# A change to a kernel

A Trainium2 kernel in raw Bass. Each change is traced through the code before it is run; then its result is given, and at the end why.

## The inputs

From the reference program:

~~~python
D_MODEL = 1024
BATCH = 1
SEQ = 256
DEPTH = 2
N_META = 16
ATT_BLOCK = 128
ATT_HEADS = 16
ATT_HEAD_DIM = 64
DN_HEADS = 8
DN_HEAD_DIM = 128
DN_CONV = 4
DN_CHUNK = 64
FFN_DIM = 2816
FFN_CONV = 3
N_ATTN_LAYERS = (DEPTH + 1) // 2
N_DN_LAYERS = DEPTH // 2
ATT_HD = ATT_HEADS * ATT_HEAD_DIM
DN_HD = DN_HEADS * DN_HEAD_DIM
ATT_IN = 4 * ATT_HD + ATT_HEADS
DN_IN = 4 * DN_HD + 2 * DN_HEADS
EPS = 1e-6
NEG = -1e30
N_A = DEPTH // 2
N_B = DEPTH - N_A
H_A = 16
NOPE_A = 64
ROPE_A = 32
V_A = 64
Q_LORA = 768
KV_LORA = 256
WIDTH_A = H_A * V_A
QBLOCK = 128
H_B = 16
HD_B = 64
WIDTH_B = H_B * HD_B
MOBA_BLOCK = 256
MOBA_TOPK = 3
QCHUNK = 8
THETA = 10000.0
LN_EPS = 1e-5
RMS_EPS = 1e-6
ALPHA = (2 * DEPTH) ** 0.25
BETA = (8 * DEPTH) ** (-0.25)
_drawn_inputs = setup_inputs
def setup_inputs(seed=0):
    out = dict(first_inputs(seed))
    for name, value in second_inputs(seed + 1).items():
        if name != "x":
            out[name + "_2"] = value
    return out
def setup_inputs(seed=0):
    import zlib
    import numpy as np
    out = dict(_drawn_inputs(seed))
    spreads = {}
    factors = {'mla_q_norm_2': 8.0, 'mla_kv_norm_2': 8.0}
    for name, (base, spread) in spreads.items():
        noise = np.random.default_rng([zlib.crc32(name.encode()), seed]).standard_normal(out[name].shape)
        drawn = base * np.exp(spread * noise) if base else spread * noise
        out[name] = __import__('jax').numpy.asarray(drawn.astype(out[name].dtype))
    for name, factor in factors.items():
        out[name] = (out[name] * factor).astype(out[name].dtype)
    return out
~~~

## The kernel

This version passes the check below. Parts that the changes do not touch are left out, as marked.

~~~python
from contextlib import ExitStack
import numpy as np
import concourse.bass as bass
from concourse import mybir
F32 = mybir.dt.float32
F32R = mybir.dt.float32r
ALU = mybir.AluOpType
ACT = mybir.ActivationFunctionType
AX = mybir.AxisListType.X
P = 128
D = 1024
KT = D // P
META = 16
SEQ = 256
T = META + SEQ
# ... lines 16 to 19 left out
DNH = 8
C = 96
NC = 3
TP = C * NC
PAD = TP - T
SLOTS = 3
LEVELS = 7
ROWS = 40
CHUNK = 8 * P
GROUPS, ROW = 4, 32
# ... lines 30 to 37 left out
def tables():
    t = {}
    t["ident"] = np.eye(P)
    t["ones"] = np.ones((P, P))
    t["head_ones"] = np.kron(np.eye(2), np.ones((64, 64)))
# ... lines 43 to 45 left out
    t["own_head_a"] = np.kron(np.array([[1.0], [0.0], [1.0]] + [[0.0]] * 5), np.eye(16))
    t["rms_eps"] = np.full((P, 1), RMS_EPS)
    t["rms_eps_row"] = np.full((P, 1), RMS_EPS * ROW * ROW)
    t["ln_eps_row"] = np.full((P, 1), LN_EPS * ROW * ROW)
    def rot(dim, copies):
# ... lines 51 to 54 left out
        return np.kron(np.eye(copies), m)
# ... lines 56 to 73 left out
    j, i = np.arange(C)[:, None], np.arange(C)[None, :]
    t["later"] = np.where(i >= j, 0.0, NEG)
    lev = [((j // (2 * b) == i // (2 * b)) & (i % (2 * b) < b) & (j % (2 * b) >= b)) * 1.0
           for b in (1 << n for n in range(1, LEVELS))]
    t["levels"] = np.concatenate(lev, 1)
# ... lines 79 to 89 stand in the diff
    return t
def table_columns():
    at, where = 0, {}
    for name, a in tables().items():
        where[name] = (a.shape[0], at, a.shape[1])
        at += a.shape[1]
    return where, at
PARAMS = [("mix_pre", 2 * KT), ("mix_post", 2 * KT), ("ffn_pre", 2 * KT), ("ffn_post", 2 * KT),
          ("q_gain", 1), ("k_gain", 1), ("b_forget", 1), ("a_log", 1), ("dt_bias", 1), ("o_gain", 1),
# ... lines 99 to 101 left out
    at, where = 0, {}
# ... lines 103 to 109 left out
STREAM = [("w_forget", "s16", 1), ("w_attn", "attn", PAIRS), ("w_attn_out", "out", 2), ("w_up0", "up", FT // 2),
          ("w_down0", "down", KT), ("w_beta_a", "s64", 1), ("w_dn", "attn", DNH), ("w_dn_out", "out", 2),
# ... lines 112 to 126 left out
        before = self.base + self.n
# ... lines 128 to 132 left out
def wait(eng, sem, value):
    if not isinstance(value, int) or value > 0:
        eng.wait_ge(sem, value)
def build(nc, x, table, params, w, out):
    tcol, tw = table_columns()
    pcol, pw = param_columns()
    unit0, at = {}, 0
# ... lines 140 to 143 left out
    with ctx:
        def sb(name, shape, rows=P):
            return ctx.enter_context(nc.sbuf_tensor(name, [rows, *shape], F32))
        def sem(name):
            return ctx.enter_context(nc.semaphore(name))
        banks = ctx.enter_context(nc.psum_tensor("banks", [P, 8, 512], F32))
        bank = [banks[:, i, :] for i in range(8)]
# ... lines 151 to 154 left out
        ctx.enter_context(nc.sbuf_tensor("slab", [P, SLAB // 4 + 16], F32))
# ... lines 156 to 173 left out
        o_hi, o_lo = put_o("o_hi", [KT, T], dtype=F32R), put_o("o_lo", [KT, T], dtype=F32R)
        x_op, o_op = (x_hi, x_lo), (o_hi, o_lo)
        sq = sb("sq", [SLOTS, T])
        root = sb("root", [T])
        rstd = sb("rstd", [T])
# ... lines 179 to 182 left out
        def tb(name):
            rows, at, n = tcol[name]
            return tab[0:rows, at:at + n]
        def pr(name):
            at, n = pcol[name]
            return par[:, at:at + n]
        ident, ones, head_ones = tb("ident"), tb("ones"), tb("head_ones")
        eps = {"rms": tb("rms_eps"), "rms_row": tb("rms_eps_row"), "ln_row": tb("ln_eps_row")}
# ... lines 191 to 223 left out
        put.at = rest
# ... lines 225 to 248 left out
        put.at = 0
# ... lines 250 to 267 left out
        put_o.at = O_AT
# ... lines 269 to 272 left out
        put_o.at = inv_at
        inv_r = put_o("inv_r", [2, T], dtype=F32R)
        put_x.at = X_AT
# ... lines 276 to 280 left out
        o_gate = m
        neg_a = sb("neg_a", [1], 64)
        o_raw = kn_all
        dn = {n: sem("dn_" + n) for n in (
            "tap", "conv", "sq", "ssq", "root", "inv", "gate", "bq", "bk", "row", "diff", "kn", "qn", "vt", "vt_out",
            "kk", "qq", "kt", "kt_out", "dec", "erow", "at", "qk", "qd", "raw", "negexp", "fixed", "two", "rows", "bg", "bgt",
            "pair", "clear", "x", "x_out", "dd", "d", "t", "d_in", "ks", "r", "u", "u_out", "o", "o_out", "s_up", "s_new",
            "osq", "osum", "oroot", "ohi", "olo", "oinv", "onorm", "ospread", "zero", "pads", "bgt_out", "eg", "ot")}
# ... lines 289 to 295 left out
        def split_hi(act, name, u, q):
# ... lines 297 to 300 left out
            nc.scalar.activation(w_hi[:, q, 0:wd], raw[:, q, 0:wd], ACT.Copy).then_inc(hi_done, 1)
        def split_lo(dve, name, u, q):
            n, wd = chunk(name, u, q), chunk_width(name, q)
            dve.wait_ge(hi_done, n + 1)
            nc.vector.tensor_tensor(w_lo[:, q, 0:wd], raw[:, q, 0:wd], w_hi[:, q, 0:wd].bitcast(F32),
                                    ALU.subtract).then_inc(lo_done, 1)
# ... lines 307 to 348 left out
        FULL, TAIL, LAST = (0, T), (META - 4, T), (META, T)
        SPANS = {"pre0": FULL, "post0": FULL, "pre1": FULL, "post1": FULL, "pre2": FULL, "post2": TAIL, "pre3": TAIL, "post3": LAST,
# ... lines 351 to 361 left out
        def width(cols):
            return (cols[1] - cols[0]) // GROUPS
        def grouped(ap):
            return ap.rearrange("p (g t) -> p g t", g=GROUPS)
        def spread_of(cols):
            return banks[:, 4:8, SPREAD_AT:SPREAD_AT + width(cols)]
        def square(act, src, name, j, cols):
            n = sq0[name] + j
            wait(act, sq_used, n - SLOTS + 1)
            nc.scalar.activation(sq[:, n % SLOTS, cols[0]:cols[1]], src, ACT.Square).then_inc(sq_ready, 1)
        def sum_tile(pe, name, j, tiles, cols, static_j=None, where=7):
# ... lines 373 to 378 left out
            n_t = width(cols)
# ... lines 380 to 384 left out
        def spread_pe(pe, name):
            pe.wait_ge(inverse_done, root_no[name])
            n_t = SPANS[name][1] - SPANS[name][0]
# ... lines 388 to 393 left out
        def prime(act, name):
            n = PRIMES.index(name)
            wait(act, primed, n)
            nc.scalar.activation(prime_out[:], eps["rms"], ACT.Sqrt).then_inc(primed, 1)
        PRIMES = ["pre0", "post0", "post1", "post2", "post3", "lat_q", "var1", "var2"]
        def rms_root(act, name, count, cols, dst, where=7, e="rms_row"):
            act.wait_ge(sq_used, sq0[name] + dict(REDUCE)[name])
            n_t = width(cols)
            nc.scalar.activation(dst[:, 0:n_t], bank[where][:, 0:n_t], ACT.Sqrt,
                                 bias=eps[e], scale=float(ROW * ROW) / count).then_inc(root_done, 1)
        def invert_root(dve, name, cols, src, dst):
            dve.wait_ge(root_done, root_no[name])
            nc.vector.reciprocal(dst[:, 0:width(cols)], src[:, 0:width(cols)]).then_inc(inverse_done, 1)
            dve.wait_ge(spread_done, root_no[name])
        def pre_norm_act(act, name, cols, h_base, between=None):
# ... lines 409 to 417 left out
            rms_root(act, name, D, cols, root, where=3)
            x_split_act(act, m, cols, KT * int(name[3]), (xt_ready, KT * int(name[3])))
        def keep_clock(count):
            for _ in range(count):
                nc.tensor.matmul(bank[0][:, 0:2 * P], ones_r, fixed_r[:, 0:2 * P], start=True, stop=True)
# ... lines 423 to 425 left out
        def x_split_act(act, src, cols, base, ready):
            for j in range(KT):
                act.wait_ge(ready[0], ready[1] + j + 1)
                nc.scalar.activation(x_hi[:, j, cols[0]:cols[1]], src[:, j, cols[0]:cols[1]], ACT.Copy).then_inc(xh_ready, 1)
        def x_split_dve(dve, src, cols, base, j):
            dve.wait_ge(xh_ready, base + j + 1)
            nc.vector.tensor_tensor(x_lo[:, j, cols[0]:cols[1]], src[:, j, cols[0]:cols[1]],
                                    x_hi[:, j, cols[0]:cols[1]].bitcast(F32), ALU.subtract).then_inc(x_ready, 1)
        def pre_norm_dve(dve, st, name, gain, cols):
            invert_root(dve, name, cols, root, rstd)
            base = KT * int(name[3])
            for j in range(KT + 1):
                if j < KT:
                    nc.vector.scalar_tensor_tensor(grouped(m[:, j, cols[0]:cols[1]]), grouped(h[:, j, cols[0]:cols[1]]),
# ... lines 440 to 442 left out
        def post_norm_dve(dve, st, name, gain, cols):
            invert_root(dve, name, cols, root, rstd)
            c0, c1 = cols
            marks = []
            for j in range(KT + (4 if name == "post3" else 2)):
                if j < KT:
                    marks.append(st(nc.vector.scalar_tensor_tensor(
                        grouped(m[:, j, c0:c1]), grouped(m[:, j, c0:c1]), gain[:, j:j + 1], spread_of(cols), ALU.mult, ALU.mult)))
                if 2 <= j < KT + 2:
                    st.settle(marks[j - 2])
                    nc.vector.tensor_tensor(h[:, j - 2, c0:c1], h[:, j - 2, c0:c1], m[:, j - 2, c0:c1],
                                            ALU.add).then_inc(h_ready, 1)
                if name == "post3" and j >= 4:
                    x_split_dve(dve, h, cols, X_BASE["post3"], j - 4)
        def out_part(pe, wname, norm, src, cols, first_wait, mean, j, ks):
            c0, c1 = cols
            if ks[0] == 0:
                if j >= 4:
# ... lines 461 to 467 stand in the diff
                mm.then_inc(chunk_used, 1)
        def out_add(pe, wname, norm, cols, mean, j):
            c0, c1 = cols
            if not mean:
                sum_tile(pe, norm, j, KT, cols)
                return
            pe.wait_ge(z_ready, ZB[wname] + j + 1)
            mm = nc.tensor.matmul(bank[7][:, c0:c1], ones, m[:, j, c0:c1], start=j == 0, stop=j == KT - 1)
            if j == KT - 1:
                mm.then_inc(sum_done, 1)
        def tail_pe(pe, f, wname, norm, cols, mean):
            g = 8 * f + PAIRS
            def o_wait(pe_, k):
                pe_.wait_ge(o_ready, 8 * f + k + 1)
            def part(j, k0, k1):
                out_part(pe, wname, norm, o_op, cols, o_wait, mean, j, range(k0, k1))
            def add(j):
                out_add(pe, wname, norm, cols, mean, j)
# ... lines 486 to 500 left out
            add(0)
            part(4, 0, KT)
            add(1)
            add(2)
            part(5, 0, KT)
            add(3)
            add(4)
            part(6, 0, KT)
            add(5)
# ... lines 510 to 512 left out
        def out_pe(pe, wname, norm, src, src_tiles, cols, first_wait, mean=False):
            down = src_tiles == FT
            c0, c1 = cols
            def tile(j, jr):
                if not down:
                    out_part(pe, wname, norm, src, cols, first_wait, mean, j, range(KT))
                    return
                if jr >= 2 or not isinstance(j, int):
                    pe.wait_ge(z_ready if mean else sq_ready, (ZB[wname] if mean else sq0[norm]) + j - 1)
                k = 0
                for q in range(4):
                    weights_here(pe, wname, j, q)
                    for t_ in range(chunk_width(wname, q) // P):
                        if isinstance(j, int) and j == 0:
                            first_wait(pe, k)
                        mm = product(bank[4 + jr % 2][:, c0:c1], q, t_ * P, src, k, cols, k == 0, k == src_tiles - 1)
                        k += 1
                    mm.then_inc(chunk_used, 1)
            def add(j, static=None):
                if mean:
                    pe.wait_ge(z_ready, ZB[wname] + j + 1)
                    mm = nc.tensor.matmul(bank[7][:, c0:c1], ones, m[:, j, c0:c1], start=j == 0, stop=j == KT - 1)
                    if j == KT - 1:
                        mm.then_inc(sum_done, 1)
                else:
                    sum_tile(pe, norm, j, KT, cols, static_j=static)
            if down:
                tile(0, 0)
                tile(1, 1)
                add(0)
                with pe.Fori(1, KT // 2) as i:
                    for r in range(2):
                        tile(i * 2 + r, r)
                        add(i * 2 + (r - 1), static=(r - 1) % 2)
                add(KT - 1)
            else:
                for j in range(KT):
                    tile(j, j)
                    if j:
                        add(j - 1)
                add(KT - 1)
# ... lines 554 to 569 left out
        def out_act(act, wname, norm, cols):
            c0, c1 = cols
            split = out_splits(act, split_hi, wname)
            def tile(j, r):
# ... lines 574 to 577 left out
                nc.scalar.activation(m[:, j, c0:c1], dst[:, c0:c1], ACT.Copy).then_inc(m_ready, 1)
                n = j + sq0[norm]
                wait(act, sq_used, n - 1)
                nc.scalar.activation(sq[:, r, c0:c1], dst[:, c0:c1], ACT.Square).then_inc(sq_ready, 1)
# ... lines 582 to 607 left out
        def ln_dve(dve, st, wname, n_ln):
            split = out_splits(dve, split_lo, wname)
            c0, c1 = META, T
            for j in range(KT):
                dve.wait_ge(chunk_used, out_tile_done(wname, j))
                nc.vector.scalar_tensor_tensor(m[:, j, c0:c1], h[:, j, c0:c1], ALPHA, bank[j % 4][:, c0:c1],
                                               ALU.mult, ALU.add).then_inc(z_ready, 1)
# ... lines 615 to 619 left out
            for j in range(KT):
                nc.vector.tensor_tensor(m[:, j, c0:c1], m[:, j, c0:c1], root2[:, c0:c1],
                                        ALU.subtract).then_inc(m_ready, 1)
# ... lines 623 to 634 left out
        def ln_act(act, wname, n_ln):
# ... lines 636 to 645 left out
            for j in range(KT):
                act.wait_ge(ln_scaled, g0 + j + 1)
                bias = pr("ln_b")[:, g0 + j:g0 + j + 1]
                nc.scalar.activation(h[:, j, c0:c1], m[:, j, c0:c1], ACT.Identity, bias=bias).then_inc(h_ready, 1)
                if n_ln == 1:
                    nc.scalar.activation(x_hi[:, j, c0:c1], m[:, j, c0:c1], ACT.Identity, bias=bias).then_inc(xh_ready, 1)
# ... lines 652 to 668 left out
        def pe_project(pe, f, p, aw):
# ... lines 670 to 684 left out
            def queries():
                wait(pe, q_ready, g)
                feature("q", bank[0][:, 0:c1 - c0]).then_inc(chunk_used, 1)
            def keys():
                if f == 1:
                    feature("q1", bank[0][:, 256:512]).then_inc(chunk_used, 1)
                wait(pe, k_ready, g)
# ... lines 692 to 696 left out
            def sides():
# ... lines 698 to 706 left out
                else:
                    nc.tensor.matmul(bank[0][:, 0:n], tb("rot64"), q_raw[:, 0:n], start=True, stop=True).then_inc(q_side, 1)
                    pe.wait_ge(k_copied, copied)
                    nc.tensor.matmul(bank[1][:, 0:n], tb("rot64"), k_raw[:, 0:n], start=True, stop=True).then_inc(k_side, 1)
            def values():
                wait(pe, v_ready, g)
# ... lines 713 to 726 left out
            def gates(part=range(KT)):
                if 0 in part:
                    wait(pe, gate_ready, g)
# ... lines 730 to 742 left out
        def pe_scores(pe, f, p):
# ... lines 744 to 747 left out
            wait(pe, o_taken, g)
            wait(pe, pt_taken, 2 * g)
# ... lines 750 to 851 left out
        def attention_act(act, st, f):
# ... lines 853 to 911 left out
            def value_rows(p):
                if f != 1:
                    act.wait_ge(chunk_used, projected(f, p, "v"))
                    nc.scalar.activation(v_f[:, 0:n], bank[2][:, 0:n], ACT.Copy).then_inc(vf_ready, 1)
            def value_copy(p):
# ... lines 917 to 923 left out
                if f == 0:
                    nc.scalar.activation(v_s[0:META, 0, :], bank[2][0:META, 0:P], ACT.Copy)
                    nc.scalar.activation(v_s[:, 1:3, :], bank[2][:, P:3 * P], ACT.Copy).then_inc(v_ready, 1)
                else:
                    nc.scalar.activation(v_s[:, 0:2, :], bank[2][:, 0:2 * P], ACT.Copy).then_inc(v_ready, 1)
                act.wait_ge(chunk_used, projected(f, p, "g"))
                wait(act, gate_ready, g)
# ... lines 931 to 967 left out
        def attention_dve(dve, st, f):
# ... lines 969 to 972 left out
            def maxima(p):
# ... lines 974 to 976 left out
                for hh in range(2):
# ... lines 978 to 986 left out
                    nc.vector.tensor_tensor(s_m[:, hh, lo:hi], src[:, lo:hi], mask[:, lo:hi], ALU.add).then_inc(s_taken, 1)
# ... lines 988 to 993 left out
            def norm(p, which):
# ... lines 995 to 1005 left out
                if which == "q":
                    wait(dve, k_ready, g)
# ... lines 1008 to 1023 left out
                nc.vector.tensor_tensor(dst[rr, 0:n], dst[rr, 0:n], t_sin[rr, 0:n], ALU.add).then_inc(ready, 1)
            def norm_k(p):
                if f == 2:
# ... lines 1027 to 1031 left out
                    nc.vector.tensor_tensor(k_n[:, 0:n], k_n[:, 0:n], t_sin[:, 0:n], ALU.add).then_inc(k_ready, 1)
# ... lines 1033 to 1052 left out
            def outputs(p):
                g = p + 8 * f
                dve.wait_ge(o_done, g + 1)
                wait(dve, o_ready, g)
# ... lines 1057 to 1059 left out
            def outputs_lo(p):
                g = p + 8 * f
                dve.wait_ge(o_taken, g + 1)
                nc.vector.tensor_tensor(o_lo[:, p, c0:c1], o_tmp[:, 0:n], o_hi[:, p, c0:c1].bitcast(F32),
                                        ALU.subtract).then_inc(o_ready, 1)
            def gates(p):
                g = p + 8 * f
                dve.wait_ge(th_ready, g + 1)
                wait(dve, o_taken, g)
                if f == 0:
                    nc.vector.tensor_scalar(gate[:, 0:n], th[:, 0:n], 1.0, None, ALU.add).then_inc(gate_ready, 1)
# ... lines 1071 to 1132 left out
        def ffn_pe(pe, f):
# ... lines 1134 to 1152 left out
            def hid_wait(pe_, k):
                pe_.wait_ge(hid_ready, FT * f + k + 1)
            out_pe(pe, f"w_down{f}", f"post{2 * f + 1}", hid_op, FT, (0, T) if f == 0 else (META, T), hid_wait)
# ... lines 1156 to 1158 left out
        def ffn_act(act, st, f):
# ... lines 1160 to 1169 left out
            def rest(u, r):
# ... lines 1171 to 1176 left out
                nc.scalar.activation(hid_op[0][:, u * 2 + r, o0:T], hid[:, r, o0:T], ACT.Copy).then_inc(hid_hi_ready, 1)
# ... lines 1178 to 1186 left out
        def ffn_dve(dve, st, f):
            o0 = 0 if f == 0 else META
            def step(u, r):
# ... lines 1190 to 1192 left out
                for back in (1, 2):
                    lo = max(o0, back)
                    for half, y in ((0, g_y), (1, u_y)):
                        ins = nc.vector.scalar_tensor_tensor(y[:, r, lo:T], bank[2 * r + half][:, lo - back:T - back],
                                                             conv_w(f, j, half, 2 - back), y[:, r, lo:T], ALU.mult, ALU.add)
# ... lines 1198 to 1206 left out
                nc.vector.tensor_tensor(hid_op[1][:, j, o0:T], hid[:, r, o0:T], hid_op[0][:, j, o0:T].bitcast(F32),
                                        ALU.subtract).then_inc(hid_ready, 1)
# ... lines 1209 to 1215 left out
        def ffn_pool(pool, f):
# ... lines 1217 to 1220 left out
                    pool.wait_ge(gelu_done, g + 1)
                    if not (isinstance(u, int) and u == 0 and f == 0):
                        pool.wait_ge(hid_ready, g - 1)
                    nc.gpsimd.tensor_tensor(hid[:, r, o0:T], g_e[:, r, o0:T], u_y[:, r, o0:T], ALU.mult).then_inc(prod_ready, 1)
            unit(0)
# ... lines 1226 to 1231 stand in the diff
            def feature(d, which):
                weights_here(pe, "w_dn", d, which)
                dst = bank[3] if which == 3 else dn_bank(d, which)
                for k in range(KT):
                    mm = product(dst[:, 0:T], which, k * P, x_op, k, (0, T), k == 0, k == KT - 1)
                mm.then_inc(chunk_used, 1)
            def head_sum(d, which):
                pos = d + 32 * which
                pe.wait_ge(dn["sq"], 2 * d + which + 1)
                nc.tensor.matmul(bank[7][0:ROWS, 0:T], tb("one_of")[:, ROWS - pos:2 * ROWS - pos], (q_sq, k_sq)[which][:, 0:T],
# ... lines 1242 to 1251 left out
            def spread(h):
# ... lines 1253 to 1256 left out
                wait(pe, dn["qn"], h)
                wait(pe, dn["kn"], h)
                nc.tensor.matmul(bank[1][:, 0:T], sel_r[:, h, :], inv_r[:, 1, :], start=True, stop=True).then_inc(dn["bk"], 1)
                nc.tensor.matmul(bank[0][:, 0:T], sel_r[:, h, :], inv_r[:, 0, :], start=True, stop=True).then_inc(dn["bq"], 1)
                wait(pe, dn["dec"], h)
                gc_of = sum_gc_r[:, 0:C]
                nc.tensor.matmul(bank[5][0:C, 0:TP], gc_of, rows_d[:, h, :], start=True, stop=False)
                for c in range(NC):
                    cc = slice(c * C, (c + 1) * C)
                    nc.tensor.matmul(bank[5][0:C, cc], rows_d[:, h, cc], gc_neg_r[:], start=False, stop=False)
                nc.tensor.matmul(bank[5][0:C, 0:TP], ident_r[:], later_r[:], start=False, stop=True).then_inc(dn["diff"], 1)
                wait(pe, dn["erow"], h)
                nc.tensor.matmul(bank[4][:, 0:TP], sum_gc_r, rows_d[:, h, :], start=True, stop=True).then_inc(dn["row"], 1)
            def turn_values(h):
                wait(pe, dn["vt_out"], h)
# ... lines 1272 to 1276 left out
            def prepare(h):
                pe.wait_ge(dn["kn"], h + 1)
                wait(pe, dn["at"], h)
# ... lines 1280 to 1284 left out
                wait(pe, dn["qk"], h)
# ... lines 1286 to 1290 left out
                wait(pe, dn["kt_out"], NC * h)
# ... lines 1292 to 1315 left out
            def x_of(n):
                pe.wait_ge(dn["d_in"], n - DNH + 1)
                wait(pe, dn["x_out"], n - DNH - 1)
                for c in range(NC):
                    cc = slice(c * C, (c + 1) * C)
                    mm = nc.tensor.matmul(bank[n % 2][0:C, cc], a_tr[:, n % DNH, cc], d_in[:, n % DNH, cc], start=True, stop=True)
                mm.then_inc(dn["x"], 1)
            def update(n):
                pe.wait_ge(dn["x_out"], n - DNH + 1)
                pe.wait_ge(dn["d"], n - 1)
                for c in range(NC):
                    cc = slice(c * C, (c + 1) * C)
                    mm = nc.tensor.matmul(bank[2 + n % 2][0:C, cc], x_slot(n)[:, cc], d_tr[:, n % DNH, cc], start=True, stop=True)
                mm.then_inc(dn["dd"], 1)
            def turn(n):
                pe.wait_ge(dn["d"], n + 1)
                wait(pe, dn["d_in"], n - 1)
                for c in range(NC):
                    cc = slice(c * C, (c + 1) * C)
# ... lines 1335 to 1340 left out
                    update(n - 1)
                back = n - (0 if n < DNH else 2)
                if n < DNH or DNH <= back < (LEVELS - 1) * DNH:
                    turn(back)
            def squares(hd):
# ... lines 1346 to 1353 stand in the diff
                    g = c * DNH + hd
                    if c:
                        pe.wait_ge(dn["s_new"], g - DNH + 1)
                        wait(pe, dn["r"], g - 1 - DNH)
                        nc.tensor.matmul(bank[hd % 2][0:C, 0:P], kn_all[:, hd, cc], s_t[:, hd, :], start=True,
                                         stop=True).then_inc(dn["ks"], 1)
                def second_half(hd):
# ... lines 1361 to 1368 left out
                    wait(pe, dn["u_out"], g - 1)
                    nc.tensor.matmul(bank[2 + hd % 2][0:C, 0:P], d_tr[:, hd, cc], rhs, start=True, stop=True).then_inc(dn["u"], 1)
                def third(hd):
                    g = c * DNH + hd
                    pe.wait_ge(dn["u_out"], g + 1)
                    wait(pe, dn["o_out"], g - 1)
# ... lines 1375 to 1378 left out
                    if c < NC - 1:
                        wait(pe, dn["s_new"], g - 1)
                        nc.tensor.matmul(bank[6 + hd % 2][:, 0:P], kd_all[:, hd, c, :], u_st[:, hd % 2, :], start=True,
                                         stop=True).then_inc(dn["s_up"], 1)
                for hd in range(DNH + (2 if c < NC - 1 else 4)):
                    if hd < DNH:
                        first_half(hd)
                    if 0 <= hd - 1 < DNH:
                        second_half(hd - 1)
                    if 0 <= hd - 2 < DNH:
# ... lines 1389 to 1402 stand in the diff
        def dn_act(act, st):
            bb = slice(32, 40)
            small_splits(act, split_hi, "w_beta_a")
            act.wait_ge(chunk_used, chunk("w_beta_a", 0, 3) + 1)
            act.wait_ge(dn["zero"], 1)
            nc.scalar.activation(bg[0:8, PAD:TP], bank[3][0:8, 0:T], ACT.Copy).then_inc(dn["raw"], 1)
            def tap(d, which, dst):
                act.wait_ge(chunk_used, chunk("w_dn", d, which) + 1)
                nc.scalar.activation(dst[:, d, PAD:TP], dn_bank(d, which)[:, 0:T], ACT.Copy,
                                     scale=dn_conv_w(d, which, 3)).then_inc(dn["tap"], 1)
            def silu_sq(d, which, y, s):
                act.wait_ge(dn["conv"], 3 * d + which + 1)
                st(nc.scalar.activation(y[:, d, PAD:TP], y[:, d, PAD:TP], ACT.Silu))
                st.settle()
                wait(act, dn["ssq"], 2 * (d - 1) + which + 1)
                nc.scalar.activation(s[:, 0:T], y[:, d, PAD:TP], ACT.Square).then_inc(dn["sq"], 1)
            def project(d):
# ... lines 1420 to 1429 left out
                st(nc.scalar.activation(v_all[:, d, PAD:TP], v_all[:, d, PAD:TP], ACT.Silu))
                act.wait_ge(chunk_used, chunk("w_dn", d, 3) + 1)
                nc.scalar.activation(o_gate[:, d, :], bank[3][:, 0:T], ACT.Silu).then_inc(dn["gate"], 1)
                split_hi(act, *after, 3)
            def exponent():
# ... lines 1435 to 1438 left out
                nc.scalar.activation(neg_a[bb], pr("a_log")[bb], ACT.Exp).then_inc(dn["negexp"], 1)
            def logarithm():
                st.settle()
                nc.scalar.activation(sd_a[bb], sd_b[bb], ACT.Ln, bias=ones[bb, 0:1]).then_inc(ln_done, 1)
            def fixed_operands():
                for c in range(NC):
                    st(nc.scalar.activation(later_r[:, c * C:(c + 1) * C], tb("later"), ACT.Copy))
                st.settle()
                nc.scalar.activation(ident_r[:], tb("ident_c"), ACT.Copy).then_inc(dn["fixed"], 1)
                nc.scalar.activation(gc_neg_r[:], tb("sum_gc")[:, 0:C], ACT.Copy, scale=-1.0).then_inc(dn["fixed"], 1)
                nc.scalar.activation(bg[0:8, PAD:TP], bg[0:8, PAD:TP], ACT.Sigmoid).then_inc(dn["bg"], 1)
            def value_copy(h):
                act.wait_ge(dn["vt"], h + 1)
                nc.scalar.activation(vb_all[:, h, :, :], bank[2][0:C, 0:NC * P], ACT.Copy).then_inc(dn["vt_out"], 1)
            def decays(h):
                act.wait_ge(dn["diff"], h + 1)
                wait(act, dn["qk"], h - 1)
                wait(act, dn["kt_out"], NC * (h - 1))
                nc.scalar.activation(dec[:, h % 2, :], bank[5][0:C, 0:TP], ACT.Exp).then_inc(dn["dec"], 1)
                act.wait_ge(dn["row"], h + 1)
                wait(act, dn["qd"], h - 1)
# ... lines 1460 to 1478 left out
            st(nc.scalar.activation(prime_out[:], eps["rms"], ACT.Sqrt))
            act.wait_ge(dn["ssq"], 2 * DNH)
            nc.scalar.activation(root[0:ROWS, 0:T], bank[7][0:ROWS, 0:T], ACT.Sqrt, bias=eps["rms"][0:ROWS]).then_inc(dn["root"], 1)
            act.wait_ge(dn["bgt"], 1)
            nc.scalar.activation(bg_t[:], bank[1][0:C, 0:NC * 64], ACT.Copy).then_inc(dn["bgt_out"], 1)
# ... lines 1484 to 1494 left out
            for n in range((LEVELS - 1) * DNH):
# ... lines 1496 to 1499 left out
                nc.scalar.activation(dst, src, ACT.Copy).then_inc(dn["d_in"], 1)
            for c in range(NC):
                for hd in range(DNH + (1 if c < NC - 1 else 2)):
                    if hd < DNH:
# ... lines 1504 to 1508 left out
                        nc.scalar.activation(u_st[:, hd % 2, :], bank[2 + hd % 2][0:C, 0:P], ACT.Copy,
                                             scale=bg_t[:, c, hd:hd + 1]).then_inc(dn["u_out"], 1)
                    if 1 <= hd <= DNH:
                        g = c * DNH + hd - 1
                        act.wait_ge(dn["o"], g + 1)
                        nc.scalar.activation(o_raw[:, hd - 1, c * C:(c + 1) * C], bank[4 + (hd - 1) % 2][:, 0:C],
                                             ACT.Copy).then_inc(dn["o_out"], 1)
# ... lines 1516 to 1528 stand in the diff
            small_splits(dve, split_lo, "w_beta_a")
            dve.wait_ge(chunk_used, chunk("w_beta_a", 0, 3) + 1)
            dve.wait_ge(dn["zero"], 1)
            nc.vector.tensor_scalar(sd_c[bb], bank[3][bb, 0:T], pr("dt_bias")[bb], None, ALU.add).then_inc(dn["raw"], 1)
            def conv(d, which, y):
                dve.wait_ge(dn["tap"], 3 * d + which + 1)
                for back in (1, 2, 3):
                    ins = nc.vector.scalar_tensor_tensor(y[:, d, PAD + back:TP], dn_bank(d, which)[:, 0:T - back],
                                                         dn_conv_w(d, which, 3 - back), y[:, d, PAD + back:TP], ALU.mult, ALU.add)
# ... lines 1538 to 1551 left out
            def gates():
# ... lines 1553 to 1555 left out
                st(nc.vector.scalar_tensor_tensor(sd_c[bb], sd_c[bb], 0.0, sd_a[bb], ALU.max, ALU.add))
                st.settle()
                st(nc.vector.tensor_scalar(g_pad[bb, PAD:TP], sd_c[bb], neg_a[bb], None, ALU.mult))
                st.settle()
                for c in range(NC):
                    cc = slice(c * C, (c + 1) * C)
                    ins = nc.vector.tensor_tensor_scan(bg[bb, cc], one_row[bb, 0:C], g_pad[bb, cc], 0.0, ALU.mult, ALU.add)
                    st(ins) if c < NC - 1 else ins.then_inc(dn["bg"], 1)
            def two_parts():
# ... lines 1565 to 1569 left out
                st(nc.vector.tensor_tensor(bg_two[64:128], bg[0:64], rows_d[0:64, 0, :].bitcast(F32), ALU.subtract))
            def own_rows():
                st.settle()
                nc.vector.tensor_tensor(rows_d[:], bg_two[:].unsqueeze(1).to_broadcast([P, DNH, TP]),
                                        tb("own_head").unsqueeze(2).to_broadcast([P, DNH, TP]), ALU.mult).then_inc(dn["rows"], 1)
            def selectors():
                nc.vector.tensor_tensor(sel_r[:], ones.unsqueeze(1).to_broadcast([P, DNH, P]),
                                        tb("own_head").unsqueeze(2).to_broadcast([P, DNH, P]), ALU.mult).then_inc(dn["rows"], 1)
            def inverses():
                dve.wait_ge(dn["root"], 1)
# ... lines 1580 to 1582 left out
                for which in range(2):
                    r = slice(32 * which, 32 * which + 8)
                    nc.vector.tensor_copy(inv_r[r, which, :], rstd[r, 0:T]).then_inc(dn["inv"], 1)
                for which in range(2):
                    r, lo = slice(32 * which, 32 * which + 8), slice(64 + 32 * which, 72 + 32 * which)
                    dve.wait_ge(dn["inv"], which + 1)
                    nc.vector.tensor_tensor(inv_r[lo, which, :], rstd[r, 0:T], inv_r[r, which, :].bitcast(F32),
                                            ALU.subtract).then_inc(dn["inv"], 1)
                dve.wait_ge(dn["eg"], 1)
                st(nc.vector.tensor_scalar(nbz[:], eg_t[:], -1.0, None, ALU.mult))
            def normalise(h):
                dve.wait_ge(dn["bk"], h + 1)
                nc.vector.tensor_tensor(kn_all[:, h, PAD:TP], kn_all[:, h, PAD:TP], bank[1][:, 0:T], ALU.mult).then_inc(dn["kn"], 1)
                dve.wait_ge(dn["bq"], h + 1)
                wait(dve, dn["qd"], h - 1)
# ... lines 1598 to 1631 left out
            for n in range(DNH):
                dve.wait_ge(dn["pair"], n + 1)
                nc.vector.tensor_tensor(by_chunk(d_tr[:, n, :]), tb("ident_c").unsqueeze(1).to_broadcast([C, NC, C]),
                                        by_chunk(x_st[:, n % 4, :]), ALU.subtract).then_inc(dn["d"], 1)
            for n in range(DNH, LEVELS * DNH + 1):
                if n < LEVELS * DNH:
                    lv = n // DNH
                    dve.wait_ge(dn["clear"], lv)
                    wait(dve, dn["dd"], n - DNH - 1)
                    dve.wait_ge(dn["x"], n - DNH + 1)
                    masks = tb("levels")[:, (lv - 1) * C:lv * C].unsqueeze(1).to_broadcast([C, NC, C])
                    nc.vector.tensor_tensor(lower(by_chunk(x_slot(n)), lv), lower(by_chunk(bank[n % 2][0:C, 0:TP]), lv),
                                            lower(masks, lv), ALU.mult).then_inc(dn["x_out"], 1)
                if n > DNH:
                    k, lv = n - 1, (n - 1) // DNH
                    dve.wait_ge(dn["dd"], k - DNH + 1)
                    nc.vector.tensor_tensor(upper(by_chunk(d_tr[:, k % DNH, :]), lv), upper(by_chunk(d_tr[:, k % DNH, :]), lv),
                                            upper(by_chunk(bank[2 + k % 2][0:C, 0:TP]), lv), ALU.subtract).then_inc(dn["d"], 1)
            for c in range(NC):
                def residual(hd):
# ... lines 1652 to 1654 left out
                    nc.vector.scalar_tensor_tensor(r_st[:, hd % 2, :], bank[hd % 2][0:C, 0:P], nbz[:, c, hd:hd + 1],
                                                   vb_all[:, hd, c, :], ALU.mult, ALU.add).then_inc(dn["r"], 1)
                def state(hd):
                    g = c * DNH + hd
                    dve.wait_ge(dn["s_up"], g + 1)
                    if c == 0:
                        nc.vector.tensor_copy(s_t[:, hd, :], bank[6 + hd % 2][:, 0:P]).then_inc(dn["s_new"], 1)
# ... lines 1662 to 1687 stand in the diff
        def x_slot(n):
            return x_st[:, n // DNH % 2 * 2 + n % 2, :]
        def half_of(ap, lv, which):
            b = 1 << lv
            if C % (2 * b):
# ... lines 1693 to 1698 left out
        def dn_pool(pool):
            pool.wait_ge(chunk_used, chunk("w_dn", DNH - 1, 3) + 1)
            nc.gpsimd.memset(q_st[:, :, 0:PAD], 0.0).then_inc(dn["pads"], 1)
            for n in range(DNH):
# ... lines 1703 to 1705 left out
                nc.gpsimd.tensor_tensor(by_chunk(x_st[:, n % 4, :]), by_chunk(a_tr[:, n, :]),
                                        tb("pairs").unsqueeze(1).to_broadcast([C, NC, C]), ALU.mult).then_inc(dn["pair"], 1)
# ... lines 1708 to 1713 left out
        def latent_pe(pe):
# ... lines 1715 to 1731 left out
            nc.tensor.matmul(bank[3][:, c0:c1], tb("rot32"), kr_raw[:], start=True, stop=True).then_inc(kr_rot, 1)
# ... lines 1733 to 1738 left out
        def latent_act(act, st):
# ... lines 1740 to 1742 left out
            def tile(j):
                act.wait_ge(chunk_used, out_tile_done("w_latent", j))
                nc.scalar.activation(m[:, j, c0:c1], bank[j % 2][:, c0:c1], ACT.Copy).then_inc(z_lat, 1)
# ... lines 1746 to 1748 left out
            def high(j):
                act.wait_ge(lat_t, j + 1)
                nc.scalar.activation(lat_op[0][:, j, c0:c1], m[:, j, c0:c1], ACT.Copy).then_inc(lat_hi_ready, 1)
# ... lines 1752 to 1761 left out
            nc.scalar.activation(kr_raw[:], bank[3][:, c0:c1], ACT.Copy).then_inc(kr_seen, 1)
# ... lines 1763 to 1765 left out
        def latent_dve(dve, st):
# ... lines 1767 to 1772 left out
            def low(j):
                dve.wait_ge(lat_hi_ready, j + 1)
                nc.vector.tensor_tensor(lat_op[1][:, j, c0:c1], m[:, j, c0:c1], lat_op[0][:, j, c0:c1].bitcast(F32),
                                        ALU.subtract).then_inc(lat_ready, 1)
# ... lines 1777 to 1798 left out
            nc.vector.tensor_tensor(k_1[0:64], kr_cos[0:64], kr_sin[0:64], ALU.add).then_inc(kr_ready, 1)
# ... lines 1800 to 1853 left out
        def _(act):
            st = Steps(act, act_step)
            def constants_and_first_weight():
                act.wait_ge(s_in, 32)
                nc.scalar.activation(ones_r, ones, ACT.Copy).then_inc(ones_ready, 1)
                nc.scalar.activation(sum_gc_r, tb("sum_gc"), ACT.Copy).then_inc(ones_ready, 1)
# ... lines 1860 to 1865 left out
            nc.scalar.activation(sp_c[0:16], bank[3][0:16, 0:T], ACT.Identity, bias=pr("b_forget")[0:16]).then_inc(z_known, 1)
# ... lines 1867 to 1871 left out
            nc.scalar.activation(sp_a[0:16], sp_b[0:16], ACT.Ln, bias=ones[0:16, 0:1]).then_inc(ln_done, 1)
# ... lines 1873 to 1925 left out
        def _(pool):
# ... lines 1927 to 1932 left out
            nc.gpsimd.memset(v_all[:, :, 0:PAD], 0.0).then_inc(dn["zero"], 1)
# ... lines 1934 to 1937 left out
def lay_out(inp):
# ... lines 1939 to 1943 left out
        return np.ascontiguousarray(np.stack([np.concatenate(x, 1) for x in lists])).astype(f32, copy=False)
# ... lines 1945 to 1975 left out
    where, width = param_columns()
    par = np.zeros((P, width), f32)
    def put(name, a, r0=0):
        at, n = where[name]
# ... lines 1980 to 2014 left out
        rows, at, n = table_columns()[0][name]
# ... lines 2016 to 2025 left out
~~~

## The check

Each version is built for the chip and then run in the instruction-level simulator with its race detector on. The run must end, and the outputs must be finite and agree with the reference within bounds. A version can fail by a data race, a semaphore race, a deadlock, NaN or inf, wrong values, a read of memory that it has not written, or a refusal by the build. The simulator fills memory that was never written with NaN and refuses most reads of bytes that still belong to an earlier tile.

## Change 1, to the kernel above

~~~diff
--- before.py
+++ after.py
@@ -79,11 +79,11 @@
     t["pairs"] = ((i == j + 1) & (j % 2 == 0)) * 1.0
     t["ident_c"] = np.eye(C)
     t["one_of"] = np.tile(np.arange(2 * ROWS) == ROWS, (P, 1)) * 1.0
-    t["row_to"] = np.repeat(np.eye(DNH), P, 1)
     own = np.zeros((P, DNH))
     for r0 in (0, 32, 64, 96):
         own[r0 + np.arange(8), np.arange(8)] = 1.0
     t["own_head"] = own
+    t["row_to"] = np.repeat(own, P, 1)
     plain, cos, sin = np.ones((64, SEQ)), np.cos(angles(32))[0:32], np.sin(angles(32))[0:32]
     sin = np.concatenate([-sin[0:16], sin[16:32]], 0)
     t["mla_q"] = np.concatenate([np.concatenate([plain, cos, sin], 0), np.concatenate([cos, sin, plain], 0)], 1)
@@ -461,7 +461,7 @@
                     pe.wait_ge(z_ready if mean else sq_ready, (ZB[wname] if mean else sq0[norm]) + j - 3)
                 weights_here(pe, wname, j // 4, j % 4)
             for k in ks:
-                if j == 0:
+                if j == 0 and first_wait:
                     first_wait(pe, k)
                 mm = product(bank[j % 4][:, c0:c1], j % 4, k * P, src, k, cols, k == 0, k == KT - 1)
             if ks[-1] == KT - 1:
@@ -1226,6 +1226,7 @@
             with pool.Fori(1, FT // 2) as u:
                 unit(u)
         GAP_HEADS = 4
+        O_AT_PSUM = [hd % (DNH - 1) * width(TAIL) for hd in range(DNH)]
         def dn_bank(d, which):
             return bank[which + 4 * (d % 2)]
         def dn_pe(pe):
@@ -1346,8 +1347,12 @@
                 pe.wait_ge(dn["osq"], hd + 1)
                 if hd == 0:
                     pe.wait_ge(dn["s_new"], 2 * DNH)
-                nc.tensor.matmul(bank[6][0:DNH, 0:T], tb("one_of")[:, ROWS - hd:ROWS + DNH - hd], sq[:, hd % 2, :],
-                                 start=hd == 0, stop=hd == DNH - 1).then_inc(dn["osum"], 1)
+                n_t = width(TAIL)
+                for g in range(GROUPS):
+                    at = TAIL[0] + g * n_t
+                    mm = nc.tensor.matmul(bank[6][ROW * g:ROW * (g + 1), 0:n_t], tb("one_of")[:, ROWS - hd:ROWS - hd + ROW],
+                                          sq[:, hd % 2, at:at + n_t], start=hd == 0, stop=hd == DNH - 1)
+                mm.then_inc(dn["osum"], 1)
             for c in range(NC):
                 cc = slice(c * C, (c + 1) * C)
                 def first_half(hd):
@@ -1389,14 +1394,39 @@
                         third(hd - 2)
                     if c == NC - 1 and hd >= 4:
                         squares(hd - 4)
+            def spread_o(hd):
+                n_t, at = width(TAIL), O_AT_PSUM[hd]
+                for g in range(GROUPS):
+                    r = slice(ROW * g, ROW * (g + 1))
+                    mm = nc.tensor.matmul(bank[4 + g][:, at:at + n_t], tb("row_to")[r, hd * P:(hd + 1) * P], rstd[r, 0:n_t],
+                                          start=True, stop=True)
+                mm.then_inc(dn["ospread"], 1)
+            keep_clock(8)
             pe.wait_ge(dn["oinv"], 1)
-            for hd in range(DNH):
-                wait(pe, dn["onorm"], hd - 1)
-                nc.tensor.matmul(bank[4 + hd % 2][:, 0:T], tb("row_to")[:, hd * P:(hd + 1) * P], rstd[0:DNH, 0:T],
-                                 start=True, stop=True).then_inc(dn["ospread"], 1)
-            def o_wait(pe_, k):
-                pe_.wait_ge(dn["olo"], k + 1)
-            out_pe(pe, "w_dn_out", "post2", o_op, KT, TAIL, o_wait)
+            for hd in range(DNH - 1):
+                spread_o(hd)
+            keep_clock(10)
+            for k in range(KT):
+                if k == KT - 2:
+                    pe.wait_ge(dn["onorm"], DNH - 1)
+                    spread_o(DNH - 1)
+                pe.wait_ge(dn["olo"], k + 1)
+                for j in range(4):
+                    out_part(pe, "w_dn_out", "post2", o_op, TAIL, None, False, j, [k])
+            def add(j):
+                out_add(pe, "w_dn_out", "post2", TAIL, False, j)
+            add(0)
+            out_part(pe, "w_dn_out", "post2", o_op, TAIL, None, False, 4, range(KT))
+            add(1)
+            add(2)
+            out_part(pe, "w_dn_out", "post2", o_op, TAIL, None, False, 5, range(KT))
+            add(3)
+            add(4)
+            out_part(pe, "w_dn_out", "post2", o_op, TAIL, None, False, 6, range(KT))
+            add(5)
+            out_part(pe, "w_dn_out", "post2", o_op, TAIL, None, False, 7, range(KT))
+            add(6)
+            add(7)
         def dn_conv_w(d, which, tap):
             cw = pr("dn_conv").rearrange("p (h a t) -> p h a t", h=DNH, a=3)
             return cw[:, d, which, tap:tap + 1]
@@ -1516,13 +1546,14 @@
                     if c == NC - 1 and hd >= 2:
                         act.wait_ge(dn["o_out"], 2 * DNH + hd - 1)
                         wait(act, dn["osum"], hd - 3)
-                        nc.scalar.activation(sq[:, hd % 2, :], o_raw[:, hd - 2, PAD:TP], ACT.Square).then_inc(dn["osq"], 1)
+                        nc.scalar.activation(sq[:, hd % 2, TAIL[0]:T], o_raw[:, hd - 2, PAD + TAIL[0]:TP],
+                                             ACT.Square).then_inc(dn["osq"], 1)
             act.wait_ge(dn["osum"], DNH)
-            nc.scalar.activation(root[0:DNH, 0:T], bank[6][0:DNH, 0:T], ACT.Sqrt, bias=eps["rms"][0:DNH],
+            nc.scalar.activation(root[:, 0:width(TAIL)], bank[6][:, 0:width(TAIL)], ACT.Sqrt, bias=eps["rms"],
                                  scale=1.0 / P).then_inc(dn["oroot"], 1)
             for hd in range(DNH):
-                act.wait_ge(dn["ot"], hd + 1)
-                nc.scalar.activation(o_hi[:, hd, :], o_gate[:, hd, :], ACT.Copy).then_inc(dn["ohi"], 1)
+                act.wait_ge(dn["onorm"], hd + 1)
+                nc.scalar.activation(o_hi[:, hd, TAIL[0]:T], o_gate[:, hd, TAIL[0]:T], ACT.Copy).then_inc(dn["ohi"], 1)
             out_act(act, "w_dn_out", "post2", TAIL)
         def dn_dve(dve, st):
             bb = slice(32, 40)
@@ -1662,26 +1693,32 @@
                     else:
                         nc.vector.scalar_tensor_tensor(s_t[:, hd, :], s_t[:, hd, :], g_last[:, hd, c:c + 1],
                                                        bank[6 + hd % 2][:, 0:P], ALU.mult, ALU.add).then_inc(dn["s_new"], 1)
-                for hd in range(DNH + 2):
+                def gated(hd):
+                    dve.wait_ge(dn["o_out"], 2 * DNH + hd + 1)
+                    nc.vector.tensor_tensor(o_gate[:, hd, TAIL[0]:T], o_raw[:, hd, PAD + TAIL[0]:TP], o_gate[:, hd, TAIL[0]:T],
+                                            ALU.mult).then_inc(dn["ot"], 1)
+                for hd in range(DNH + (2 if c < NC - 1 else 4)):
                     if hd < DNH and c:
                         residual(hd)
-                    if hd >= 2 and c < NC - 1:
+                    if 2 <= hd < DNH + 2 and c < NC - 1:
                         state(hd - 2)
+                    if c == NC - 1 and hd >= 4:
+                        gated(hd - 4)
             dve.wait_ge(dn["oroot"], 1)
-            nc.vector.reciprocal(rstd[0:DNH], root[0:DNH]).then_inc(dn["oinv"], 1)
-            for hd in range(DNH + 2):
+            n_t = width(TAIL)
+            nc.vector.reciprocal(rstd[:, 0:n_t], root[:, 0:n_t]).then_inc(dn["oinv"], 1)
+            dve.wait_ge(dn["ot"], DNH)
+            for hd in range(DNH + 1):
                 if hd < DNH:
                     dve.wait_ge(dn["ospread"], hd + 1)
-                    nc.vector.scalar_tensor_tensor(o_raw[:, hd, PAD:TP], o_raw[:, hd, PAD:TP], pr("o_gain"),
-                                                   bank[4 + hd % 2][:, 0:T], ALU.mult, ALU.mult).then_inc(dn["onorm"], 1)
-                if 0 <= hd - 1 < DNH:
-                    dve.wait_ge(dn["onorm"], hd)
-                    nc.vector.tensor_tensor(o_gate[:, hd - 1, :], o_raw[:, hd - 1, PAD:TP], o_gate[:, hd - 1, :],
-                                            ALU.mult).then_inc(dn["ot"], 1)
-                if hd >= 2:
-                    dve.wait_ge(dn["ohi"], hd - 1)
-                    nc.vector.tensor_tensor(o_lo[:, hd - 2, :], o_gate[:, hd - 2, :], o_hi[:, hd - 2, :].bitcast(F32),
-                                            ALU.subtract).then_inc(dn["olo"], 1)
+                    at = O_AT_PSUM[hd]
+                    o_cols = grouped(o_gate[:, hd, TAIL[0]:T])
+                    nc.vector.scalar_tensor_tensor(o_cols, o_cols, pr("o_gain"), banks[:, 4:8, at:at + n_t],
+                                                   ALU.mult, ALU.mult).then_inc(dn["onorm"], 1)
+                if hd:
+                    dve.wait_ge(dn["ohi"], hd)
+                    nc.vector.tensor_tensor(o_lo[:, hd - 1, TAIL[0]:T], o_gate[:, hd - 1, TAIL[0]:T],
+                                            o_hi[:, hd - 1, TAIL[0]:T].bitcast(F32), ALU.subtract).then_inc(dn["olo"], 1)
             out_dve(dve, "w_dn_out")
         def by_chunk(ap):
             return ap.rearrange("p (c t) -> p c t", c=NC)
~~~

### Trace

1. Hunks in order.
- Tables: `row_to` becomes `np.repeat(own, P, 1)`, 128 × 1024, placed after `own_head`.
- `out_part`: `first_wait` may be `None`.
- `O_AT_PSUM`: with `width(TAIL)` = (272−12)/4 = 65, offsets are 0, 65, 130, 195, 260, 325, 390, 0.
- `squares`: four matmuls into `bank[6]` partitions 32g..32g+31, columns 0:65; one `osum` per head.
- `dn_pe` tail: `spread_o` writes banks 4..7; `keep_clock` writes bank 0; `out_part` writes banks 0..3, `k` outermost for j 0..3; waits on `oinv`, `onorm`, `olo`.
- `dn_act`: Square, Sqrt and `o_hi` narrowed to TAIL; `o_hi` waits on `onorm` in place of `ot`.
- `dn_dve`: `gated` moved into the last chunk (`o_out`, `ot`); full-height reciprocal; normalisation reads `banks[:, 4:8, at:at+65]`; `o_lo` follows `ohi`.

2. Shapes of `squares`. `one_of` is 128 × 80 with ones in column 40. The slice `40-hd : 72-hd` has 32 columns, the ones at index hd. For g = 0..3, `at` = 12, 77, 142, 207, ending at 272, exactly the range `sq[:, hd % 2, TAIL[0]:T]` that ScalarE writes. Output partitions start at 0, 32, 64, 96. All 32 rows of each quadrant are written, rows 8..31 with zero sums. The Trainium skill page "PSUM — Partial Sum Buffer" says `first_mm` clears bits per bank and written quadrant, so the four groups, one per quadrant, leave each other's bits alone. Sqrt over `bank[6][:, 0:65]` reads only written values; zero rows give sqrt(1e-6) = 1e-3, reciprocal 1000, finite.

3. `spread_o` operands. `tb("row_to")[r, hd*P:(hd+1)*P]` and `rstd[r, 0:65]` both start at partition 32g; row 32g+hd is ones and the other 31 rows are zero, so the finite 1000s drop out. Each row tile has its own bank 4+g. The largest column is 390+65 = 455 ≤ 512. `start=True` clears bits, not data, so the earlier heads' columns survive. `grouped(o_gate[:, hd, 12:272])` is [128, 4, 65], matching `banks[:, 4:8, at:at+65]`, and group g maps to tokens 12+65g as in step 2. The table keeps its 1024 columns, so `tw` is unchanged.

4. `gated`. It waits `o_out` ≥ 16+hd+1, the copy of chunk 2 of head hd into `o_raw`. In-place use of `o_gate` by the normalisation is closed by `dve.wait_ge(dn["ot"], DNH)`; trips hd = 4..11 give 8 increments. Can it deadlock? At c = 2, trip 4: `residual(4)` then `gated(0)` needs `o_out` 17, from `third(0)`, which needs `u_out` 17 and so `residual(0)` only. Trip 7: `gated(3)` needs `third(3)`. No cycle forms. ScalarE's Square also only reads `o_raw`, which no longer has a VectorE writer.

5. `keep_clock(8)` writes `bank[0][:, 0:256]`, last read by `residual(6)` of chunk 2. TensorE's `second_half(7)` takes its `rhs` under lines left out (1361 to 1368), so that wait cannot be quoted. A printed chain exists only if `second_half` waits on `r`; the point rests on unseen lines.

6. Writes of `spread_o(0)` against earlier readers. `pe.wait_ge(dn["oinv"], 1)` follows `oroot`, the Sqrt that read bank 6. Banks 4 and 5 were read by ScalarE copies counted by `o_out`; `squares(7)` waits `osq` 8, whose Square waits `o_out` ≥ 16+9−1 = 24. Bank 7 was read by `state`, covered by `s_new` ≥ 16 in `squares(0)`. Every earlier reader has finished.

7. Does VectorE read banks 4..7 while TensorE still writes them? TensorE runs `for hd in range(DNH - 1): spread_o(hd)` with no wait between heads; the old `wait(pe, dn["onorm"], hd - 1)` and the alternation `bank[4 + hd % 2]` are removed. VectorE at hd = 0 waits only `ospread` ≥ 1 and then reads `banks[:, 4:8, 0:65]`, all 128 partitions. At that moment TensorE is free to run `spread_o(1)`, writing `bank[4+g][:, 65:130]`, all 128 partitions, through `spread_o(6)` at 390:455. Middle trip: hd = 3 reads 195:260 after `ospread` 4, beside writes of heads 4..6. No semaphore orders read hd against write hd+1 in either direction: `dve.wait_ge(dn["ot"], DNH)` concerns VectorE's own work, and after `oinv`, which precedes these reads, TensorE first waits on VectorE at `olo` ≥ 1, after all seven spreads. The bytes are disjoint, the banks and quadrants the same. The same PSUM page warns that a TensorE write and a VectorE read on one bank × quadrant collide at disjoint columns too, and that guards must go by bank. This is an unordered same-bank pair for heads 0..5, with six spreads (24 matmuls) left after the first increment.

8. `spread_o(7)` at k = 6 writes columns 0:65 after `onorm` ≥ 7, so heads 0..6 have been read. VectorE reads head 7 after `ospread` 8. At trip hd = 7 VectorE waits `ospread` 8 before producing `olo` 7; TensorE issues `spread_o(7)` before `pe.wait_ge(dn["olo"], 7)`. `onorm` 7 comes from trip 6, which of the spreads needs `ospread` 7 only. The order is live and this last trip is guarded.

9. `olo` chain. ScalarE copies `o_hi` hd after `onorm` hd+1; VectorE forms `o_lo` hd−1 after `ohi` hd. Trip 8 gives `olo` 8, matching k = 7. The product reads columns TAIL only, the written range.

10. Weight chunks. At k = 0, `weights_here` runs for j = 0..3; `chunk_used` increments at k = 7 in order j = 0..3, the old order of counts. `w_hi[:, q]` has a place per q, so four chunks coexist. Whether the split of chunks 0..3 waits on counts issued later lies in left-out lines; `tail_pe` has the same printed continuation but its opening is also left out. Each j accumulates in its own bank, `start` at k = 0 after `keep_clock(10)` on the same queue.

11. Banks 0..3 at k = 0: banks 2 and 3 were read by `u_st` copies, closed by `third(7)` waiting `u_out` 24. For j ≥ 4, `sq_ready` ≥ `sq0`+j−3 closes the reuse. `add(0)` writes bank 7 after `olo` 8, which follows `ohi` 8 and `onorm` 8, the last read of bank 7.

12. Weighing. Shapes, values, counts and liveness close on printed lines; steps 5 and 10 lean on unseen lines and give no finding. Step 7 stands: TensorE writes into banks 4..7 and VectorE reads of those banks lack any ordering for heads 0..5. Overlap in time depends on the schedule, but the missing order holds on every schedule. A detector going by bytes alone would let it through, which leaves some chance of a pass. The forecast is a PSUM bank conflict.

Verdict before the run: it fails with a data race (chance of passing: 33 in 100).

### Result

The version failed with a data race.

~~~text
PsumBankConflict: PSUM bank conflict (core 0): DVE READ(banks) and the earlier PE WRITE(banks) both use PSUM bank 4, partitions 0-31, and nothing orders them: the earlier instruction is PE instruction #4636 and engine DVE is only synchronized with PE instructions through #4627.
Prior Instruction I-4401 :  PE Matmult out=[dt.float32@banks_set+2243:[[4096, 128], [1, 65]]] in=[dt.float32@rstd_set:[[272, 32], [1, 65]], dt.float32@tab_set+3963:[[4603, 32], [1, 128]]] start_tensor_calc=True stop_tensor_calc=True tile_size=(32, 128) tile_position=(0, 0) 
Current Instruction I-11104 : DVE TensorScalarPtr wait:S[dn_ospread]>=1 out=[dt.float32@m_set+12:[[2176, 128], [1, 260]]] in=[dt.float32@m_set+12:[[2176, 128], [1, 260]], dt.float32@par_set+69:[[470, 128], [1, 1]], dt.float32@banks_set+2048:[[4096, 128], [512, 4], [1, 65]]] op0=AluOpType.mult reverse0=False op1=AluOpType.mult reverse1=False apply_transpose=False is_tensor_scalar_addr=False is_scalar_tensor_tensor=True is_tensor_tensor_scan=False negate_second_output=False  update:S[dn_onorm]++1
~~~

## Trying a fix

Step 7 found this. VectorE's head 0 read (`dn_ospread` at least 1, PE through #4627) lacks order against #4636, `spread_o(3)` writing bank 4 at column 195, 2243 − 2048. Reads must await all seven spreads; waiting there keeps the batch of spreads, while `onorm` guards the eighth.

~~~diff
--- before.py
+++ after.py
@@ -1711,5 +1711,5 @@
             for hd in range(DNH + 1):
                 if hd < DNH:
-                    dve.wait_ge(dn["ospread"], hd + 1)
+                    dve.wait_ge(dn["ospread"], max(hd + 1, DNH - 1))
                     at = O_AT_PSUM[hd]
                     o_cols = grouped(o_gate[:, hd, TAIL[0]:T])
~~~

Heads 0 to 6 are read only after `ospread` 7, so no spread is left in flight; `spread_o(7)` still waits for `onorm` 7 and head 7 for `ospread` 8. The seven spreads wait for no normalisation, so no cycle is added. What remains is hidden behind the first fault: the early `keep_clock(8)` writes of bank 0, and the four weight chunks at k = 0, whose splits likely precede the `o_hi` loop. Chance of passing: 85 in 100.

The patched version passed the check.

The run confirms that the wait for `ospread` 7 orders the seven spreads before the first read; the patched version was not run on a chip. It cures the fault; the overlap of the first reads with later spreads, which it ends, was the fault itself. "Reads must await all seven spreads" is too strong: a wait by TensorE on `onorm` before each later spread would also do. That the splits precede the `o_hi` loop was a guess at left-out lines.

## Why change 1 failed

The Trainium skill page "PSUM — Partial Sum Buffer" gives the rule that decides the case: two engines on one bank × 32-partition quadrant at the same time collide whatever the columns, raising `PSUM_COLLISION` with mostly wrong reads, so results on a chip suffer wherever the two overlap in time (not run). Before the change, `bank[4 + hd % 2]` with `wait(pe, dn["onorm"], hd - 1)` kept writer and reader apart.

The trace in hindsight. Step 7 decided it. Step 8's guard holds, since `spread_o(7)` waits for `onorm` ≥ 7 and head 7 is read after `ospread` 8, and so does step 11's bank 7. Step 4's "so `residual(0)` only" is too narrow: in ScalarE's queue the copy that gives `o_out` 17 stands after the `u_st` copy of head 1, so head 1's residual is needed too; VectorE issues it before `gated(0)`, so step 4's finding of no cycle holds. Steps 5 and 10 rested on left-out lines; the patched version keeps `keep_clock(8)`, `keep_clock(10)` and the `k`-outermost `out_part` loop, and its pass clears them for the checker only. Step 12's doubt about a detector going by bytes alone is settled: it goes by bank and quadrant.

To carry over. When several results are packed into column ranges of one PSUM bank, check that each engine's read or write is ordered against every read or write of that bank × quadrant by another engine that could be in flight beside it, not only against those of its own columns.
